# A change to a kernel

A Trainium2 kernel in Tile. Each change is traced through the code before it is run; then its result is given, and at the end why.

## The inputs

From the reference program:

~~~python
D_MODEL = 1024
BATCH = 1
SEQ = 512
DEPTH = 1
CHUNK = 64
EPS = 1e-6
POOL_WINDOWS = (2, 4, 8, 16)
POOL_WIDTH = D_MODEL
POOL_GROUP = POOL_WIDTH // len(POOL_WINDOWS)
LRU_WIDTH = D_MODEL
LRU_BLOCKS = 16
LRU_BLOCK = LRU_WIDTH // LRU_BLOCKS
CONV_WIDTH = 4
LRU_C = 8.0
SB_HEADS = 8
SB_HEAD_DIM = 128
SB_WIDTH = SB_HEADS * SB_HEAD_DIM
Q_BLOCK = 128
N_BRANCH = 3
IN_COLS = POOL_WIDTH + LRU_WIDTH + 3 * SB_WIDTH + N_BRANCH * D_MODEL
D_FF = ((8 * D_MODEL + 3 * 256 - 1) // (3 * 256)) * 256
kernel_name = "hybrid_pool_rglru_stickbreak_block"
_drawn_inputs = setup_inputs
def setup_inputs(seed: int = 0) -> dict:
    key = jax.random.key(seed)
    ks = jax.random.split(key, 24)
    f32 = jnp.float32
    nrm = lambda k, shape, s: jax.random.normal(k, shape, f32) * s
    u = jax.random.uniform(ks[13], (DEPTH, LRU_WIDTH), f32, minval=0.9, maxval=0.999)
    p = u ** (1.0 / LRU_C)
    lru_lambda = jnp.log(p) - jnp.log1p(-p)
    return {
        "x": nrm(ks[0], (BATCH, SEQ, D_MODEL), 1.0),
        "norm_mix": 1.0 + nrm(ks[1], (DEPTH, D_MODEL), 0.02),
        "w_in": nrm(ks[2], (DEPTH, D_MODEL, IN_COLS), D_MODEL ** -0.5),
        "b_gate": nrm(ks[3], (DEPTH, N_BRANCH * D_MODEL), 0.01),
        "w_pool": nrm(ks[4], (DEPTH, len(POOL_WINDOWS), POOL_GROUP, POOL_GROUP), POOL_GROUP ** -0.5),
        "pool_scale": 1.0 + nrm(ks[5], (DEPTH, POOL_WIDTH), 0.1),
        "conv_w": nrm(ks[6], (DEPTH, CONV_WIDTH, LRU_WIDTH), CONV_WIDTH ** -0.5),
        "conv_b": nrm(ks[7], (DEPTH, LRU_WIDTH), 0.01),
        "w_rg": nrm(ks[8], (DEPTH, LRU_BLOCKS, LRU_BLOCK, LRU_BLOCK), LRU_BLOCK ** -0.5),
        "b_rg": nrm(ks[9], (DEPTH, LRU_WIDTH), 0.01),
        "w_ig": nrm(ks[10], (DEPTH, LRU_BLOCKS, LRU_BLOCK, LRU_BLOCK), LRU_BLOCK ** -0.5),
        "b_ig": nrm(ks[11], (DEPTH, LRU_WIDTH), 0.01),
        "lru_lambda": lru_lambda,
        "q_norm": 1.0 + nrm(ks[14], (DEPTH, SB_HEAD_DIM), 0.02),
        "k_norm": 1.0 + nrm(ks[15], (DEPTH, SB_HEAD_DIM), 0.02),
        "w_branch": nrm(ks[16], (DEPTH, N_BRANCH, D_MODEL, D_MODEL), D_MODEL ** -0.5),
        "w_out": nrm(ks[17], (DEPTH, D_MODEL, D_MODEL), D_MODEL ** -0.5),
        "norm_ffn": 1.0 + nrm(ks[18], (DEPTH, D_MODEL), 0.02),
        "w_ffn_gate": nrm(ks[19], (DEPTH, D_MODEL, D_FF), D_MODEL ** -0.5),
        "w_ffn_up": nrm(ks[20], (DEPTH, D_MODEL, D_FF), D_MODEL ** -0.5),
        "w_ffn_down": nrm(ks[21], (DEPTH, D_FF, D_MODEL), D_FF ** -0.5),
    }
def setup_inputs(seed=0):
    import zlib
    import numpy as np
    out = dict(_drawn_inputs(seed))
    spreads = {}
    factors = {'norm_mix': 3.849,
     'b_gate': 8.0,
     'b_rg': 56.405,
     'b_ig': 48.043,
     'q_norm': 8.0,
     'k_norm': 8.0,
     'norm_ffn': 4.571,
     'conv_b': 6.204}
    for name, (base, spread) in spreads.items():
        noise = np.random.default_rng([zlib.crc32(name.encode()), seed]).standard_normal(out[name].shape)
        drawn = base * np.exp(spread * noise) if base else spread * noise
        out[name] = __import__('jax').numpy.asarray(drawn.astype(out[name].dtype))
    for name, factor in factors.items():
        out[name] = (out[name] * factor).astype(out[name].dtype)
    return out
~~~

## The kernel

This version passes the check below. Lines that stand in the diff are not repeated here, as marked.

~~~python
from contextlib import ExitStack
import concourse.bass as bass
import concourse.tile as tile
from concourse import mybir
from concourse.masks import make_identity
from concourse._compat import with_exitstack
F32 = mybir.dt.float32
F32R = mybir.dt.float32r
BF16 = mybir.dt.bfloat16
AF = mybir.ActivationFunctionType
ALU = mybir.AluOpType
AX = mybir.AxisListType
PSUM = bass.MemoryType.PSUM
P = 128
S = 512
D = 1024
KT = D // P
NS = S // P
DFF = 2816
NF = DFF // P
EPS = 1e-6
HD = 128
QSCALE = float(HD) ** -0.5
NEG = -1.0e30
VEC_SIZES = [
    ("norm_mix", 8), ("b_gate", 24), ("pool_scale", 8), ("conv_w", 32), ("conv_b", 8),
    ("b_rg", 8), ("b_ig", 8), ("lru_lambda", 8), ("q_norm", 1), ("k_norm", 1), ("norm_ffn", 8),
]
VOFF = {}
_o = 0
for _n, _s in VEC_SIZES:
# ... lines 32 to 39 stand in the diff
def layer_kernel(ctx: ExitStack, tc: tile.TileContext, x, xt, vecs, w_in, w_pool, w_rg, w_ig,
                 w_branch, w_out, w_fg, w_fu, w_fd, out):
    nc = tc.nc
    act = nc.scalar.activation
    dve = nc.vector
    cst = ctx.enter_context(tc.tile_pool(name="cst", bufs=1))
    wp = ctx.enter_context(tc.tile_pool(name="wp", bufs=3))
    mp = ctx.enter_context(tc.tile_pool(name="mp", bufs=8))
    specs = []
    def cols(ap, k0, nk, c0, nc_):
        return ap[k0 * P:(k0 + nk) * P, c0:c0 + nc_].rearrange("(k p) c -> p k c", p=P)
    def add_chunk256(key, ap, c0):
        specs.append((key + (0,), cols(ap, 0, 4, c0, 256), 4, 256))
# ... lines 53 to 59 stand in the diff
        add_chunk256(("br", br, c), w_branch[br], c * 256)
    def add_pool(g):
        add_chunk256(("pool", g), w_in, g * 256)
    def add_lru(c):
        add_chunk256(("lru", c), w_in, 1024 + c * 256)
    add_pool(0)
    add_pool(1)
    add_gate(0, 0)
    add_pool(2)
    add_gate(0, 1)
    add_pool(3)
    add_gate(0, 2)
    add_lru(0)
    add_branch(0, 0)
    add_gate(0, 3)
    for c in range(1, 4):
# ... lines 76 to 92 stand in the diff
    for c in range(4):
        add_chunk256(("out", c), w_out, c * 256)
    for c in range(NF // 2):
        add_chunk256(("fg", c), w_fg, c * 256)
        add_chunk256(("fu", c), w_fu, c * 256)
    for e in range(2):
        for k in range(NF // 2):
            specs.append((("fd", e, k), cols(w_fd, 2 * k, 2, e * 512, 512), 2, 512))
    ready = {}
    state = {"i": 0}
    def load_split(src, shape, name, hl_alloc, dma_only=False):
        raw = wp.tile(shape, F32, tag="raw", name="raw" + name)
        nc.sync.dma_start(raw, src)
        hi, lo = hl_alloc(name)
        def split():
            act(hi, raw, AF.Copy)
            dve.tensor_tensor(lo, raw, hi.bitcast(F32), ALU.subtract)
        if dma_only:
            return hi, lo, split
        split()
        return hi, lo
    def emit_next():
        i = state["i"]
        if i >= len(specs):
            return
        key, src, a, b = specs[i]
        state["i"] = i + 1
        if i == 0:
            hi = wp.tile([P, a, b], F32R, tag="whi", name="whi0")
            lo = wp.tile([P, a, b], F32R, tag="wlo", name="wlo0")
            raw = wp.tile([P, a, b], F32, tag="raw", name="raw0")
            state["first"] = lambda c: (
                nc.sync.dma_start(raw[:, c, :], src[:, c, :]),
                act(hi[:, c, :], raw[:, c, :], AF.Copy),
                dve.tensor_tensor(lo[:, c, :], raw[:, c, :], hi[:, c, :].bitcast(F32), ALU.subtract))
            ready[key] = hi, lo
            return
        ready[key] = load_split(src, [P, a, b], str(i), lambda n: (
            wp.tile([P, a, b], F32R, tag="whi", name="whi" + n),
            wp.tile([P, a, b], F32R, tag="wlo", name="wlo" + n)))
    def weights(*key):
        while key not in ready:
            emit_next()
        while len(ready) < 3 and state["i"] < len(specs):
            emit_next()
        return ready.pop(key)
    def mm3(ps, lh, ll, rh, rl, start, stop):
        nc.tensor.matmul(ps, lh, rh, start=start, stop=False)
        nc.tensor.matmul(ps, lh, rl, start=False, stop=False)
        nc.tensor.matmul(ps, ll, rh, start=False, stop=stop)
    vt = cst.tile([P, NV], F32, tag="vt", name="vt")
    nc.sync.dma_start(vt, vecs)
    def vcol(name, i=0):
        o = VOFF[name] + i
        return vt[:, o:o + 1]
    idn = cst.tile([P, P], F32, tag="idn", name="idn")
    make_identity(nc, idn)
    ones = cst.tile([P, P], F32, tag="ones", name="ones")
    nc.gpsimd.memset(ones, 1.0)
    def use_log_exp():
        if state.get("act") != "log_exp":
            tc.keep_in_program_order(nc.scalar.preload_act_table_set("natural_log_exp_and_others"))
            state["act"] = "log_exp"
    def rsqrt(y, ms, n, sfx):
        t = cst.tile([P, n], F32, tag="rsq" + sfx, name="rsq" + sfx)
        use_log_exp()
        act(t, ms, AF.Ln)
        act(t, t, AF.Exp, scale=-0.5)
        dve.tensor_tensor(y, t, t, ALU.mult)
        dve.tensor_tensor(y, y, ms, ALU.mult)
# ... lines 163 to 170 stand in the diff
        return slot(name, F32R)
    def split_hl(src, nm):
        h = slot_r(nm + "h")
        l = slot_r(nm + "l")
        act(h, src, AF.Copy)
        dve.tensor_tensor(l, src, h.bitcast(F32), ALU.subtract)
        return h, l
    bg = []
    def tick(n=1):
        for _ in range(n):
            if bg:
                bg.pop(0)()
    def chan_chunk(key, rhs, nticks=0, pool=pmm):
        pss = [pool.tile([P, S], F32, tag="mm", name="ps_" + "_".join(map(str, key)) + f"_{j}")
               for j in range(2)]
        for half in range(2):
            wh, wl = weights(*key, half)
            for j in range(2):
                for kk in range(4):
                    k = 4 * half + kk
                    cs = slice(j * P, (j + 1) * P)
                    mm3(pss[j], wh[:, kk, cs], wl[:, kk, cs], rhs[k][0], rhs[k][1],
                        k == 0, k == KT - 1)
                tick(nticks)
        return pss
    def merge(br, c, pss, gts):
        for j in range(2):
            if br == 0:
                m = mp.tile([P, S], F32, tag="m", name=f"m{c}{j}")
                dve.tensor_tensor(m, pss[j], gts[j], ALU.mult)
                merged.append(m)
            else:
                m = merged[2 * c + j]
                dve.tensor_tensor(gts[j], pss[j], gts[j], ALU.mult)
# ... lines 205 to 217 stand in the diff
        ht = []
        def make_h(k):
            hh = slot_r(f"hh{k}")
            hl = slot_r(f"hl{k}")
            gcol = vcol("norm_mix", k)
            act(hh, xts[k], AF.Copy, scale=gcol)
            dve.scalar_tensor_tensor(hl, xts[k], gcol, hh.bitcast(F32), ALU.mult, ALU.subtract)
            ht.append((hh, hl))
        emit_next()
        for k in range(4):
            if k % 2 == 0:
                state["first"](slice(k, k + 2))
            load_xt(k)
            make_h(k)
        emit_next()
        for k in range(4, KT):
            load_xt(k)
            make_h(k)
        emit_next()
        idb = cst.tile([P, P], BF16, tag="idb", name="idb")
        make_identity(nc, idb)
        mask = cst.tile([P, P], BF16, tag="mask", name="mask")
        nc.gpsimd.memset(mask, 0.0)
        nc.gpsimd.affine_select(out=mask, in_=mask, compare_op=ALU.is_gt, fill=NEG, base=0,
                                pattern=[[-1, P]], channel_multiplier=1)
        invpos = cst.tile([P, 16], F32, tag="invpos", name="invpos")
        for i in range(16):
            nc.gpsimd.memset(invpos[:, i:i + 1], 1.0 / (i + 1))
        wth = [ap1.tile([P, w], F32R, tag=f"wth{i}", name=f"wth{i}") for i, w in enumerate(WTW)]
        wtl = [ap1.tile([P, w], F32R, tag=f"wtl{i}", name=f"wtl{i}") for i, w in enumerate(WTW)]
        nc.gpsimd.memset(wth[2][:, 0:P].bitcast(F32), 0.0)
        nc.gpsimd.memset(wtl[2][:, 0:P].bitcast(F32), 0.0)
        rx16 = cst.tile([P, 16], F32, tag="rx16", name="rx16")
        rx2 = cst.tile([P, 16], F32, tag="rx2", name="rx2")
        rx = cst.tile([P, NS], F32, tag="rx", name="rx")
        rb = ap1.tile([P, S], F32, tag="rb", name="rb")
        def input_rms():
            ssq = cst.tile([P, NS, 2], F32, tag="ssqa", name="ssqa")
            ms = cst.tile([P, NS], F32, tag="msa", name="msa")
            for n, t in enumerate(staging("xs")):
                sj, ej = divmod(n, 2)
                nc.sync.dma_start(t, x[sj * P:(sj + 1) * P, ej * 512:(ej + 1) * 512])
                act(t, t, AF.Square, accum_out=ssq[:, sj, ej:ej + 1])
            dve.tensor_tensor(ms, ssq[:, :, 0], ssq[:, :, 1], ALU.add)
            dve.tensor_scalar(ms, ms, 1.0 / D, EPS, ALU.mult, ALU.add)
            rsqrt(rx, ms, NS, "a")
            bg[0:0] = [lambda: None, rms_broadcast]
        def rms_broadcast():
            ps = paux.tile([P, S], F32, tag="aux", name="rbps")
            for s in range(NS):
                dg = slot(f"dg{s}")
# ... lines 269 to 277 stand in the diff
        dve.tensor_scalar(qg, vcol("q_norm"), QSCALE, None, ALU.mult)
        lam = vt[:, VOFF["lru_lambda"]:VOFF["lru_lambda"] + 8]
        lt = [cst.tile([P, 8], F32, tag=f"lt{i}", name=f"lt{i}") for i in range(5)]
        nlam, eb, ex, s2, acc = lt
        dve.tensor_scalar(nlam, lam, -1.0, None, ALU.mult)
        dve.tensor_tensor(ex, nlam, lam, ALU.min)
        nc.gpsimd.memset(eb, 2.718281828459045)
        nc.gpsimd.tensor_tensor(ex, eb, ex, ALU.pow)
        dve.tensor_scalar(s2, ex, 2.0, None, ALU.add)
        dve.reciprocal(s2, s2)
        dve.tensor_tensor(ex, ex, s2, ALU.mult)
        dve.tensor_tensor(s2, ex, ex, ALU.mult)
        dve.tensor_scalar(acc, s2, 1.0 / 17, 1.0 / 15, ALU.mult, ALU.add)
        for n in (13, 11, 9, 7, 5, 3, 1):
            dve.tensor_tensor(acc, acc, s2, ALU.mult)
            dve.tensor_scalar(acc, acc, 1.0 / n, None, ALU.add)
        dve.tensor_tensor(acc, acc, ex, ALU.mult)
        dve.tensor_scalar(nlam, nlam, 0.0, 0.5, ALU.max, ALU.mult)
        dve.tensor_tensor(acc, acc, nlam, ALU.add)
        cpos = cst.tile([P, 8], F32, tag="cpos", name="cpos")
# ... lines 298 to 317 stand in the diff
        pool_w = {}
# ... lines 319 to 326 stand in the diff
        def evac_u(ps, name):
            u = slot(name)
            act(u, ps, AF.Copy)
            return u
        def pool_mean(g, j, u):
            w = 2 << g
            dve.tensor_tensor(u, u, rb, ALU.mult)
            prev, sh = u, 1
            while sh < w:
                nxt = slot(f"pw{g}{j}{sh}")
                dve.tensor_copy(nxt[:, 0:sh], prev[:, 0:sh])
                dve.tensor_tensor(nxt[:, sh:], prev[:, sh:], prev[:, 0:S - sh], ALU.add)
                prev = nxt
                sh *= 2
            dve.scalar_tensor_tensor(prev[:, 0:w - 1], prev[:, 0:w - 1], float(w),
                                     invpos[:, 0:w - 1], ALU.mult, ALU.mult)
            dve.scalar_tensor_tensor(u, prev, 1.0 / w, u, ALU.mult, ALU.subtract)
            ph = slot_r(f"ph{g}{j}")
            pl = slot_r(f"pl{g}{j}")
            act(ph, u, AF.Copy)
            dve.tensor_tensor(pl, u, ph.bitcast(F32), ALU.subtract)
            pool_p.setdefault(g, []).append((ph, pl))
        def pool_back(g, j):
            wh, wl = pool_w[g // 2]
            hl = pool_p[g]
            ps = paux.tile([P, S], F32, tag="aux", name=f"pps{g}{j}")
            for kk in range(2):
                k = 2 * (g % 2) + kk
                cs = slice(j * P, (j + 1) * P)
                mm3(ps, wh[:, k, cs], wl[:, k, cs], hl[kk][0], hl[kk][1], kk == 0, kk == 1)
            yh = slot_r(f"yph{g}{j}")
            yl = slot_r(f"ypl{g}{j}")
            sc = vcol("pool_scale", 2 * g + j)
            act(yh, ps, AF.Copy, scale=sc)
            dve.scalar_tensor_tensor(yl, ps, sc, yh.bitcast(F32), ALU.mult, ALU.subtract)
            ypool.append((yh, yl))
        def queue_pool_back(g):
            for j in range(2):
                bg.append(lambda j=j: pool_back(g, j))
            if g == 1:
                bg.append(lambda: load_pool_weights(1))
        def pool_chunk(g):
            pss = chan_chunk(("pool", g), ht, 1)
            us = [evac_u(pss[j], f"up{g}{j}") for j in range(2)]
            for j in range(2):
                bg.append(lambda j=j, u=us[j]: pool_mean(g, j, u))
            if g > 0:
                queue_pool_back(g - 1)
        def gate_evac(br, c, pss):
            gts = []
            for j in range(2):
                gt = slot(f"gt{br}{c}{j}")
                dve.tensor_tensor(gt, pss[j], rb, ALU.mult)
                state["act"] = "sigmoid"
                act(gt, gt, AF.Sigmoid, bias=vcol("b_gate", 8 * br + 2 * c + j))
                gts.append(gt)
            return gts
        lw = []
        def load_lru_weights():
            for nm, src in (("r", w_rg), ("i", w_ig)):
                raw = wp.tile([P, 8, P], F32, tag="raw", name="rawl" + nm)
                nc.gpsimd.memset(raw, 0.0)
                bd = src.rearrange("(t two) i j -> two i t j", two=2)
# ... lines 390 to 397 stand in the diff
        lru = {}
        def lru_conv(ct, u):
            dve.tensor_tensor(u, u, rb, ALU.mult)
            xc = slot(f"xc{ct}")
            dve.tensor_scalar(xc, u, vcol("conv_w", 24 + ct), vcol("conv_b", ct), ALU.mult, ALU.add)
            for d in range(1, 4):
                dve.scalar_tensor_tensor(xc[:, d:], u[:, 0:S - d], vcol("conv_w", 8 * (3 - d) + ct),
                                         xc[:, d:], ALU.mult, ALU.add)
            xh = slot_r(f"xch{ct}")
            xl = slot_r(f"xcl{ct}")
            act(xh, xc, AF.Copy)
            dve.tensor_tensor(xl, xc, xh.bitcast(F32), ALU.subtract)
            lru[ct] = [xc, xh, xl]
        def lru_gates(ct):
            xc, xh, xl = lru[ct]
            res = []
            for (hi, lo), bn, nm in ((lw[0], "b_rg", "r"), (lw[1], "b_ig", "i")):
                ps = paux.tile([P, S], F32, tag="aux", name=f"lg{nm}{ct}")
                mm3(ps, hi[:, ct, :], lo[:, ct, :], xh, xl, True, True)
                t = slot(f"lt{nm}{ct}")
                act(t, ps, AF.Sigmoid, bias=vcol(bn, ct))
                res.append(t)
            r, ig = res
            dve.tensor_tensor(ig, ig, xc, ALU.mult)
            lru[ct] = [r, ig]
        def lru_tanh(cts):
            state["act"] = "lru"
            for ct in cts:
                t = slot(f"th{ct}")
                act(t, lru[ct][0], AF.Tanh, scale=cpos[:, ct:ct + 1])
                lru[ct].append(t)
        def lru_exp(cts):
            for ct in cts:
                r = lru[ct][0]
                act(r, r, AF.Exp, scale=cneg[:, ct:ct + 1])
        def lru_sqrt(cts):
            for ct in cts:
                s_ = slot(f"sq{ct}")
                act(s_, lru[ct][2], AF.Sqrt)
                lru[ct].append(s_)
        ylru = {}
        def lru_scan(ct):
            e, ix, t, s_ = lru.pop(ct)
            dve.scalar_tensor_tensor(t, e, 1.0, t, ALU.add, ALU.mult)
            dve.tensor_scalar(t, t, -1.0, 1.0, ALU.mult, ALU.add)
            dve.scalar_tensor_tensor(s_, t, 1.0, s_, ALU.add, ALU.mult)
            dve.tensor_tensor(s_, s_, ix, ALU.mult)
            h = slot(f"h{ct}")
            dve.tensor_tensor_scan(h, t, s_, 0.0, ALU.mult, ALU.add)
            ylru[ct] = h
        lru_late = []
        def lru_chunk(c):
            pss = chan_chunk(("lru", c), ht, 1)
            cts = (2 * c, 2 * c + 1)
            for j in range(2):
                u = evac_u(pss[j], f"lu{c}{j}")
                bg.append(lambda ct=cts[j], u=u: lru_conv(ct, u))
            bg.extend(lru_late)
            lru_late[:] = [lambda ct=ct: lru_scan(ct) for ct in cts]
            bg.extend([lambda ct=ct: lru_gates(ct) for ct in cts])
            bg.extend([lambda f=f: f(cts) for f in (lru_tanh, lru_exp, lru_sqrt)])
        g0 = {}
        def gate0(c):
            g0[c] = gate_evac(0, c, chan_chunk(("gate", 0, c), ht, 1))
        def branch0(c):
            merge(0, c, chan_chunk(("br", 0, c), ypool, 1), g0.pop(c))
        pool_chunk(0)
        load_pool_weights(0)
        input_rms()
        pool_chunk(1)
        gate0(0)
        pool_chunk(2)
        gate0(1)
        pool_chunk(3)
        queue_pool_back(3)
        bg.append(load_lru_weights)
        gate0(2)
        lru_chunk(0)
        branch0(0)
        gate0(3)
        for c in range(1, 4):
            lru_chunk(c)
            branch0(c)
        bg.extend(lru_late)
# ... lines 482 to 547 stand in the diff
                act(A, A, AF.Exp, scale=-1.0)
                act(A, A, AF.Ln, bias=1.0)
                dve.scalar_tensor_tensor(A, zz, 0.0, A, ALU.max, ALU.add)
                for t, c0, n in ZSEG.values():
                    if t == a:
                        seg = A[:, c0:c0 + n][:, ::-1]
                        dve.tensor_tensor_scan(seg, ones[:, 0:1].to_broadcast([P, n]), seg, 0.0,
                                               ALU.mult, ALU.add)
# ... lines 556 to 562 stand in the diff
                for n, (c0, blocks) in enumerate(((0, [(i, 0) for i in range(4)]),
                                                  (0, [(i, 1) for i in range(1, 4)]),
                                                  (P, [(3, 3), (2, 2), (3, 2)]))):
                    pt = paux.tile([P, S], F32, tag="aux", name=f"pw{h}_{n}")
                    for m, (i, k) in enumerate(blocks):
                        a, zc, _ = ZSEG[i]
                        zc += k * P
                        nc.tensor.transpose(pt[:, m * P:(m + 1) * P], st["A", a][:, zc:zc + P], idn)
                    w = len(blocks) * P
                    act(wth[n][:, c0:c0 + w], pt[:, 0:w], AF.Copy)
                    dve.tensor_tensor(wtl[n][:, c0:c0 + w], pt[:, 0:w],
                                      wth[n][:, c0:c0 + w].bitcast(F32), ALU.subtract)
            def yout():
# ... lines 576 to 615 stand in the diff
        merge(2, c, chan_chunk(("br", 2, c), ysb_hl), g2[c])
        for j in range(2):
            mt.append(split_hl(merged[2 * c + j], f"mt{c}{j}"))
# ... lines 619 to 625 stand in the diff
        act(onesr, ones, AF.Copy)
        sqsum = hp.tile([P, S], F32, tag="sqsum", name="sqsum", bufs=1)
        x1 = []
        h2 = []
        for c in range(4):
            xr = []
            for j in range(2):
                t = scratch(f"xr{c}{j}")
                nc.sync.dma_start(t, xt[(2 * c + j) * P:(2 * c + j + 1) * P, :])
                xr.append(t)
            pss = chan_chunk(("out", c), mt)
            for j in range(2):
                k = 2 * c + j
                t = mp.tile([P, S], F32, tag="m", name=f"x1{k}")
                dve.tensor_tensor(t, pss[j], xr[j], ALU.add)
                x1.append(t)
                gcol = vcol("norm_ffn", k)
                hh = hp.tile([P, S], F32R, tag="h", name=f"h2h{k}")
                hl = hp.tile([P, S], F32R, tag="h", name=f"h2l{k}")
                act(hh, t, AF.Copy, scale=gcol)
                dve.scalar_tensor_tensor(hl, t, gcol, hh.bitcast(F32), ALU.mult, ALU.subtract)
                h2.append((hh, hl))
                if k == 0:
                    act(sqsum, t, AF.Square)
                else:
                    sq = scratch(f"sq2{k}")
                    act(sq, t, AF.Square)
                    dve.tensor_tensor(sqsum, sqsum, sq, ALU.add)
        rb2 = hp.tile([P, S], F32, tag="rb2", name="rb2", bufs=1)
        def rms2():
            sh = slot_r("sqh")
            sl = slot_r("sql")
            act(sh, sqsum, AF.Copy)
            dve.tensor_tensor(sl, sqsum, sh.bitcast(F32), ALU.subtract)
            ps = pp.tile([P, S], F32, tag="mm", name="ps_rms2")
            nc.tensor.matmul(ps, onesr, sh, start=True, stop=False)
            nc.tensor.matmul(ps, onesr, sl, start=False, stop=True)
            ms = scratch("ms2")
            t = scratch("rst2")
            dve.tensor_scalar(ms, ps, 1.0 / D, EPS, ALU.mult, ALU.add)
            tc.keep_in_program_order(nc.scalar.preload_act_table_set("natural_log_exp_and_others"))
            act(t, ms, AF.Ln)
            act(t, t, AF.Exp, scale=-0.5)
            dve.tensor_tensor(rb2, t, t, ALU.mult)
            dve.tensor_tensor(rb2, rb2, ms, ALU.mult)
            dve.tensor_scalar(rb2, rb2, -0.5, 1.5, ALU.mult, ALU.add)
            dve.tensor_tensor(rb2, rb2, t, ALU.mult)
        acts = []
        bg.extend([lambda: None, rms2])
        for c in range(NF // 2):
            pg = chan_chunk(("fg", c), h2, 1)
            pu = chan_chunk(("fu", c), h2, 0, pp)
            for j in range(2):
                sg = scratch(f"sg{c}{j}")
                dve.tensor_tensor(sg, pg[j], rb2, ALU.mult)
                act(sg, sg, AF.Silu)
# ... lines 682 to 688 stand in the diff
                for j in range(4):
                    cs = slice(j * P, (j + 1) * P)
                    for kk in range(2):
                        k = 2 * kc + kk
                        mm3(pss[j], wh[:, kk, cs], wl[:, kk, cs], acts[k][0], acts[k][1],
                            k == 0, k == NF - 1)
            for j in range(4):
                c = 4 * e + j
                o = scratch(f"o{c}")
                dve.tensor_tensor(o, pss[j], rb2, ALU.mult)
                dve.tensor_tensor(o, o, x1[c], ALU.add)
                nc.sync.dma_start(out[c * P:(c + 1) * P, :], o)
_INS = ["x", "xt", "vecs", "w_in", "w_pool", "w_rg", "w_ig", "w_branch", "w_out",
        "w_ffn_gate", "w_ffn_up", "w_ffn_down"]
def kernel(**inputs):
    import numpy as _np
    import concourse.bacc as _bacc
    import concourse.tile as _tile
    from concourse import mybir as _mybir
    from concourse.bass_utils import run_bass_kernel_spmd as _run
    nc = _bacc.Bacc("TRN2", target_bir_lowering=False, num_devices=1)
    lay = {n: inputs[n][0] for n in _INS if n not in ("xt", "vecs")}
    lay["xt"] = inputs["x"][0].T
    lay["vecs"] = _np.concatenate([inputs[n].reshape(-1, P) for n, _ in VEC_SIZES]).T
    arrays, args = {}, []
    for name in _INS:
        a = _np.ascontiguousarray(lay[name])
        arrays[f"in_{name}_dram"] = a
        args.append(nc.dram_tensor(f"in_{name}_dram", a.shape, _mybir.dt.from_np(a.dtype),
                                   kind="ExternalInput").ap())
    o = nc.dram_tensor("out_0_dram", (D, S), F32, kind="ExternalOutput").ap()
    with _tile.TileContext(nc) as tc:
        layer_kernel(tc, *args, o)
    r = _run(nc, [arrays], core_ids=[0])
    return _np.ascontiguousarray(r.results[0]["out_0_dram"].T)[None]
~~~

## The check

Each version is built for the chip and then run in the instruction-level simulator with its race detector on. The run must end, and the outputs must be finite and agree with the reference within bounds. A version can fail by a data race, a semaphore race, a deadlock, NaN or inf, wrong values, a read of memory that it has not written, or a refusal by the build. The simulator fills memory that was never written with NaN and refuses most reads of bytes that still belong to an earlier tile. Tile gives a tile its slot at its first write; tiles of one tag take their slots in the order in which the code first writes them, while other ready work may be reordered; a deadlock over slots is found when the kernel is built. The race detector takes semaphore waits and drains, with what follows from them, as order. Queue order serves between TensorE's matmuls and transposes, except in the row-tile case below; on another engine it does not order a compute instruction's write after an earlier compute instruction's read, whatever the distance. It also counts as data races, when nothing orders them, two engines on one PSUM bank and 32-partition quadrant, reads included; two matmuls from different row tiles of one tiling mode into one bank and quadrant; and two Pool instructions in which different Q7 cores both read or both write the same 16 partitions, the cores being counted from each operand's start partition. A wait on an engine's compute instruction covers its earlier compute instructions. Most reads of SBUF or PSUM bytes last written under another tensor's name are refused, padding included.

## Change 1, to the kernel above

~~~diff
--- before.py
+++ after.py
@@ -32,8 +32,9 @@
     VOFF[_n] = _o
     _o += _s
 NV = _o
-ZSEG = {3: (0, 0, 512), 0: (1, 0, 128), 2: (1, 128, 384), 1: (1, 512, 256)}
-ZW = (512, 768)
+ZSEG = {3: (0, 0, 512), 0: (1, 0, 128), 2: (1, 128, 384), 1: (2, 0, 256)}
+ZORDER = ((3,), (0, 2), (1,))
+ZW = (512, 512, 256)
 WTSEG = {0: (0, 0, 0), 1: (1, 0, 1), 3: (2, 0, 2), 2: (2, 256, 2)}
 WTW = (512, 384, 512)
 @with_exitstack
@@ -53,7 +54,9 @@
         specs.append((key + (1,), cols(ap, 4, 4, c0, 256), 4, 256))
     def add_qkv(g):
         for t in range(3):
-            add_chunk256(("qkv", g, t), w_in, 2048 + t * 1024 + g * 256)
+            for kp in range(4):
+                specs.append((("qkv", g, t, kp),
+                              cols(w_in, 2 * kp, 2, 2048 + t * 1024 + g * 512, 512), 2, 512))
     def add_gate(br, c):
         add_chunk256(("gate", br, c), w_in, 5120 + br * 1024 + c * 256)
     def add_branch(br, c):
@@ -76,17 +79,13 @@
         add_lru(c)
         add_branch(0, c)
     add_qkv(0)
-    for c in range(2):
+    for c in range(3):
         add_gate(1, c)
         add_branch(1, c)
     add_qkv(1)
-    for c in range(2, 4):
-        add_gate(1, c)
-        add_branch(1, c)
-    add_qkv(2)
-    add_gate(2, 0)
-    add_qkv(3)
-    for c in range(1, 4):
+    add_gate(1, 3)
+    add_branch(1, 3)
+    for c in range(4):
         add_gate(2, c)
     for c in range(4):
         add_branch(2, c)
@@ -163,8 +162,8 @@
         dve.tensor_scalar(y, y, -0.5, 1.5, ALU.mult, ALU.add)
         dve.tensor_tensor(y, y, t, ALU.mult)
     merged = []
-    sp = ctx.enter_context(tc.tile_pool(name="sp", bufs=52))
-    pmm = ctx.enter_context(tc.tile_pool(name="pmm", bufs=3, space=PSUM))
+    sp = ctx.enter_context(tc.tile_pool(name="sp", bufs=56))
+    pmm = ctx.enter_context(tc.tile_pool(name="pmm", bufs=4, space=PSUM))
     def slot(name, dt=F32):
         return sp.tile([P, S], dt, tag="s", name=name)
     def slot_r(name):
@@ -205,13 +204,11 @@
                 dve.tensor_tensor(m, m, gts[j], ALU.add)
     with ExitStack() as mix:
         ap1 = mix.enter_context(tc.tile_pool(name="ap1", bufs=1))
-        pz = mix.enter_context(tc.tile_pool(name="pz", bufs=1, space=PSUM))
+        pz = mix.enter_context(tc.tile_pool(name="pz", bufs=2, space=PSUM))
         paux = mix.enter_context(tc.tile_pool(name="paux", bufs=2, space=PSUM))
         def staging(nm):
-            a = ap1.tile([P, 4, S], F32, tag="qk", name=nm, bufs=1)
-            return [a[:, k, :] for k in range(4)] + [
-                ap1.tile([P, S], F32, tag=t, name=f"{nm}{t}{i}", bufs=2)
-                for t in ("A0", "A1") for i in range(2)]
+            ab = [ap1.tile([P, 4, S], F32, tag=t, name=nm + t) for t in ("q", "k")]
+            return [ab[k // 4][:, k % 4, :] for k in range(KT)]
         xts = staging("xt")
         def load_xt(k):
             nc.sync.dma_start(xts[k], xt[k * P:(k + 1) * P, :])
@@ -269,9 +266,8 @@
                 dve.tensor_scalar(dg[:, 0:P], idn, rx[:, s:s + 1], None, ALU.mult)
                 nc.tensor.matmul(ps[:, s * P:(s + 1) * P], ones, dg[:, 0:P], start=True, stop=True)
             dve.tensor_copy(rb, ps)
-            for t in range(2):
-                for j in range(2):
-                    dve.tensor_copy(rx16.rearrange("p (t s j) -> p t s j", t=2, j=2)[:, t, :, j], rx)
+            for j in range(4):
+                dve.tensor_copy(rx16.rearrange("p (s j) -> p s j", j=4)[:, :, j], rx)
             dve.tensor_tensor(rx2, rx16, rx16, ALU.mult)
             dve.tensor_scalar(rx2, rx2, 1.0 / HD, None, ALU.mult)
         qg = cst.tile([P, 1], F32, tag="qg", name="qg")
@@ -298,20 +294,19 @@
         cneg = cst.tile([P, 8], F32, tag="cneg", name="cneg")
         dve.tensor_scalar(cpos, acc, 8.0, None, ALU.mult)
         dve.tensor_scalar(cneg, acc, -16.0, None, ALU.mult)
-        def tok_chunk(key, nticks=0):
-            pss = [pmm.tile([P, 2, 256], F32, tag="mm", name="ps_" + "_".join(map(str, key)) + f"_{j}")
-                   for j in range(2)]
-            for half in range(2):
-                wh, wl = weights(*key, half)
-                for h in range(2):
-                    for s in (2 * h, 2 * h + 1):
-                        ts_ = slice(s * P, (s + 1) * P)
-                        for kk in range(4):
-                            k = 4 * half + kk
-                            mm3(pss[h][:, s % 2, :], ht[k][0][:, ts_], ht[k][1][:, ts_],
-                                wh[:, kk, :], wl[:, kk, :], k == 0 and s % 2 == 0,
-                                k == KT - 1 and s % 2 == 1)
-                    tick(nticks)
+        def tok_chunk(key):
+            pss = [pmm.tile([P, S], F32, tag="mm", name="ps_" + "_".join(map(str, key)) + f"_{j}")
+                   for j in range(NS)]
+            for kp in range(4):
+                wh, wl = weights(*key, kp)
+                for s in range(NS):
+                    ts_ = slice(s * P, (s + 1) * P)
+                    for kk in range(2):
+                        k = 2 * kp + kk
+                        mm3(pss[s], ht[k][0][:, ts_], ht[k][1][:, ts_], wh[:, kk, :], wl[:, kk, :],
+                            k == 0, k == KT - 1)
+                    if s % 2 == 1:
+                        tick()
             return pss
         ypool = []
         pool_p = {}
@@ -319,8 +314,8 @@
         def load_pool_weights(h):
             raw = wp.tile([P, 4, 256], F32, tag="raw", name=f"rawp{h}")
             nc.sync.dma_start(raw, w_pool[2 * h:2 * h + 2].rearrange("g (k p) c -> p (g k) c", p=P))
-            hi = ap1.tile([P, 4, 256], F32R, tag="lhr", name=f"wph{h}", bufs=1)
-            lo = ap1.tile([P, 4, 256], F32R, tag="llr", name=f"wpl{h}", bufs=1)
+            hl = ap1.tile([P, 2, 4, 256], F32R, tag="q", name=f"wphl{h}")
+            hi, lo = hl[:, 0], hl[:, 1]
             act(hi, raw, AF.Copy)
             dve.tensor_tensor(lo, raw, hi.bitcast(F32), ALU.subtract)
             pool_w[h] = (hi, lo)
@@ -390,8 +385,8 @@
                 for two in range(2):
                     q = slice(64 * two, 64 * two + 64)
                     nc.sync.dma_start(raw[q, :, q], bd[two])
-                hi = ap1.tile([P, 8, P], F32R, tag="lh" + nm, name="lh" + nm)
-                lo = ap1.tile([P, 8, P], F32R, tag="ll" + nm, name="ll" + nm)
+                hl = ap1.tile([P, 2, 8, P], F32R, tag={"r": "q", "i": "k"}[nm], name="lw" + nm)
+                hi, lo = hl[:, 0], hl[:, 1]
                 act(hi, raw, AF.Copy)
                 dve.tensor_tensor(lo, raw, hi.bitcast(F32), ALU.subtract)
                 lw.append((hi, lo))
@@ -482,66 +477,64 @@
         ysb = {}
         ysb_hl = {}
         def qkv_group(g):
-            nticks = 1
-            qk = ap1.tile([P, 2, NS, 256], F32, tag="qk", name=f"qk{g}", bufs=1)
-            ssq = ap1.tile([P, 16], F32, tag="assq", name=f"assq{g}", bufs=2)
-            rs = ap1.tile([P, 16], F32, tag="ars", name=f"ars{g}", bufs=2)
-            for t in range(2):
-                pss = tok_chunk(("qkv", g, t), nticks)
-                for h in range(2):
-                    act(qk[:, t, 2 * h:2 * h + 2, :], pss[h], AF.Copy)
-                    sq = slot(f"sq{g}{t}{h}")
-                    act(sq, qk[:, t, 2 * h:2 * h + 2, :].rearrange("p a b -> p (a b)"), AF.Square)
-                    dve.tensor_reduce(ssq[:, 8 * t + 4 * h:8 * t + 4 * h + 4],
+            qk, rss = [], []
+            for t, tag in ((0, "q"), (1, "k")):
+                tile_ = ap1.tile([P, NS, 512], F32, tag=tag, name=f"{tag}{g}")
+                ssq = ap1.tile([P, 16], F32, tag="assq", name=f"assq{g}{t}", bufs=2)
+                rs = ap1.tile([P, 16], F32, tag="ars", name=f"ars{g}{t}", bufs=4)
+                pss = tok_chunk(("qkv", g, t))
+                for s in range(NS):
+                    act(tile_[:, s, :], pss[s], AF.Copy)
+                    sq = slot(f"sq{g}{t}{s}")
+                    act(sq, tile_[:, s, :], AF.Square)
+                    dve.tensor_reduce(ssq[:, 4 * s:4 * s + 4],
                                       sq.rearrange("p (a b) -> p a b", b=HD), AX.X, ALU.add)
-            dve.tensor_tensor(ssq, ssq, rx2, ALU.mult)
-            dve.tensor_scalar(ssq, ssq, EPS, None, ALU.add)
-            rsqrt(rs, ssq, 16, f"q{g}")
-            dve.tensor_tensor(rs, rs, rx16, ALU.mult)
+                dve.tensor_tensor(ssq, ssq, rx2, ALU.mult)
+                dve.tensor_scalar(ssq, ssq, EPS, None, ALU.add)
+                rsqrt(rs, ssq, 16, f"q{g}{t}")
+                dve.tensor_tensor(rs, rs, rx16, ALU.mult)
+                qk.append(tile_)
+                rss.append(rs)
             v = []
-            queue_attention(g, qk, v, rs)
-            pss = tok_chunk(("qkv", g, 2), nticks)
-            for h in range(2):
-                vh = slot_r(f"v{g}{h}h")
-                vl = slot_r(f"v{g}{h}l")
-                for i in range(2):
-                    act(vh[:, 256 * i:256 * i + 256], pss[h][:, i, :], AF.Copy,
-                        scale=rx[:, 2 * h + i:2 * h + i + 1])
-                for i in range(2):
-                    c = slice(256 * i, 256 * i + 256)
-                    dve.scalar_tensor_tensor(vl[:, c], pss[h][:, i, :], rx[:, 2 * h + i:2 * h + i + 1],
-                                             vh[:, c].bitcast(F32), ALU.mult, ALU.subtract)
+            queue_attention(g, qk, v, rss)
+            pss = tok_chunk(("qkv", g, 2))
+            for s in range(NS):
+                vh = slot_r(f"v{g}{s}h")
+                vl = slot_r(f"v{g}{s}l")
+                rc = rx[:, s:s + 1]
+                act(vh, pss[s], AF.Copy, scale=rc)
+                dve.scalar_tensor_tensor(vl, pss[s], rc, vh.bitcast(F32), ALU.mult, ALU.subtract)
                 v.append((vh, vl))
-        def head_tasks(g, j, qk, v, rs):
-            h = 2 * g + j
+        def head_tasks(g, j, qk, v, rss):
+            h = 4 * g + j
+            hd = slice(j * HD, (j + 1) * HD)
             st = {}
             def scale():
                 for t in range(2):
-                    blk = qk[:, t, :, j * HD:(j + 1) * HD]
-                    r = rs.rearrange("p (t s j) -> p t s j", t=2, j=2)[:, t, :, j:j + 1]
+                    blk = qk[t][:, :, hd]
+                    r = rss[t].rearrange("p (s j) -> p s j", j=4)[:, :, j:j + 1]
                     dve.tensor_tensor(blk, blk, r.to_broadcast([P, NS, HD]), ALU.mult)
             def trans():
                 for t, gcol in ((0, qg), (1, vcol("k_norm"))):
                     pt = paux.tile([P, S], F32, tag="aux", name=f"pq{h}{t}")
                     for s in range(NS):
-                        nc.tensor.transpose(pt[:, s * P:(s + 1) * P],
-                                            qk[:, t, s, j * HD:(j + 1) * HD], idn)
+                        nc.tensor.transpose(pt[:, s * P:(s + 1) * P], qk[t][:, s, hd], idn)
                     a = slot_r(f"qkh{h}{t}")
                     b = slot_r(f"qkl{h}{t}")
                     act(a, pt, AF.Copy, scale=gcol)
                     dve.scalar_tensor_tensor(b, pt, gcol, a.bitcast(F32), ALU.mult, ALU.subtract)
                     st[t] = (a, b)
             def scores(a):
-                z = pz.tile([P, 512 * (a + 1)], F32, tag=f"z{a}", name=f"z{h}_{a}")
+                z = pz.tile([P, S], F32, tag="z", name=f"z{h}_{a}")
                 qh, ql = st[0]
                 kh, kl = st[1]
-                for i in ((3,), (0, 2, 1))[a]:
+                for i in ZORDER[a]:
                     _, c0, n = ZSEG[i]
                     ii = slice(i * P, (i + 1) * P)
                     w = max(n, 256)
                     mm3(z[:, c0:c0 + w], qh[:, ii], ql[:, ii], kh[:, 0:w], kl[:, 0:w], True, False)
                     nc.tensor.matmul(z[:, c0 + n - P:c0 + n], idb, mask, start=False, stop=True)
-                A = ap1.tile([P, ZW[a]], F32, tag=f"A{a}", name=f"A{h}_{a}", bufs=2)
+                A = ap1.tile([P, S], F32, tag="A", name=f"A{h}_{a}", bufs=5)[:, 0:ZW[a]]
                 zz = z[:, 0:ZW[a]]
                 act(A, zz, AF.Abs)
                 use_log_exp()
@@ -556,7 +549,7 @@
                 dve.tensor_tensor(A, zz, A, ALU.subtract)
                 st["A", a] = A
             def expw():
-                for a in range(2):
+                for a in range(3):
                     A = st["A", a]
                     act(A, A, AF.Exp)
             def wtrans():
@@ -576,40 +569,41 @@
                 ps = paux.tile([P, S], F32, tag="aux", name=f"py{h}")
                 for n, k in enumerate((0, 1, 2, 3)):
                     t, c0, q0 = WTSEG[k]
-                    vh, vl = v[k // 2]
-                    vs = slice((k % 2) * 256 + j * HD, (k % 2) * 256 + (j + 1) * HD)
+                    vh, vl = v[k]
                     ws = slice(c0, c0 + (4 - q0) * P)
-                    mm3(ps[:, q0 * P:], vh[:, vs], vl[:, vs], wth[t][:, ws], wtl[t][:, ws],
+                    mm3(ps[:, q0 * P:], vh[:, hd], vl[:, hd], wth[t][:, ws], wtl[t][:, ws],
                         n == 0, n == 3)
-                if g < 2:
+                if g == 0:
                     y = slot(f"ysb{h}")
                     dve.tensor_copy(y, ps)
                     ysb[h] = y
                 else:
                     ysb_hl[h] = split_hl(ps, f"ys{h}")
-            return scale, trans, lambda: scores(0), lambda: scores(1), expw, wtrans, yout
+            return (scale, trans, lambda: scores(0), lambda: scores(1), lambda: scores(2), expw,
+                    wtrans, yout)
         def queue_attention(g, *qkv):
-            a, b = head_tasks(g, 0, *qkv), head_tasks(g, 1, *qkv)
-            nop = lambda: None
-            bg.extend([nop, a[0], b[0], a[1], a[2], a[3], b[1], a[4], b[2], a[5], b[3], a[6],
-                       nop, b[4], nop, b[5], nop, b[6]])
+            at = (0, 1, 2, 3, 4, 6, 7, 9)
+            period = 6
+            todo = {}
+            for j in range(4):
+                for p, f in zip(at, head_tasks(g, j, *qkv)):
+                    todo.setdefault(period * j + p, []).append(f)
+            bg.append(lambda: None)
+            for p in range(max(todo) + 1):
+                bg.append(lambda fs=todo.get(p, ()): [f() for f in fs])
         def gate_branch(br, cs):
             for c in cs:
                 gts = gate_evac(br, c, chan_chunk(("gate", br, c), ht, 1))
                 merge(br, c, chan_chunk(("br", br, c), ylru_hl, 1), gts)
         qkv_group(0)
         ylru_hl = [split_hl(ylru.pop(ct), f"yl{ct}") for ct in range(KT)]
-        gate_branch(1, (0, 1))
+        gate_branch(1, (0, 1, 2))
         qkv_group(1)
-        gate_branch(1, (2, 3))
-        qkv_group(2)
-        def gate2(c, n=1):
-            return gate_evac(2, c, chan_chunk(("gate", 2, c), ht, n))
-        g2 = [gate2(0)]
+        gate_branch(1, (3,))
+        g2 = [gate_evac(2, c, chan_chunk(("gate", 2, c), ht, 1)) for c in range(3)]
         for h in range(4):
             bg.append(lambda h=h: ysb_hl.update({h: split_hl(ysb.pop(h), f"ys{h}")}))
-        qkv_group(3)
-        g2 += [gate2(1), gate2(2, 2), gate2(3, 2)]
+        g2.append(gate_evac(2, 3, chan_chunk(("gate", 2, 3), ht, 2)))
         tick(len(bg))
     mt = []
     for c in range(4):
@@ -619,7 +613,7 @@
     with ExitStack() as ffn:
         hp = ffn.enter_context(tc.tile_pool(name="hp", bufs=16))
         tp = ffn.enter_context(tc.tile_pool(name="tp", bufs=6))
-        pp = ffn.enter_context(tc.tile_pool(name="pp", bufs=5, space=PSUM))
+        pp = ffn.enter_context(tc.tile_pool(name="pp", bufs=4, space=PSUM))
         def scratch(name):
             return tp.tile([P, S], F32, tag="t", name=name)
         onesr = cst.tile([P, P], F32R, tag="onesr", name="onesr")
@@ -682,7 +676,7 @@
                 dve.tensor_tensor(sg, sg, pu[j], ALU.mult)
                 acts.append(split_hl(sg, f"a{c}{j}"))
         for e in range(2):
-            pss = [(pmm if e == 1 and j < 3 else pp).tile([P, S], F32, tag="mm", name=f"pd{e}{j}")
+            pss = [(pmm if e == 1 else pp).tile([P, S], F32, tag="mm", name=f"pd{e}{j}")
                    for j in range(4)]
             for kc in range(NF // 2):
                 wh, wl = weights("fd", e, kc)
~~~

### Trace

1. Hunks in order.
 - `ZSEG`/`ZORDER`/`ZW`: three score tiles of 512, 512 and 256 columns.
 - `add_qkv` and the queue order: two groups of 512 columns, twelve specs `[P, 2, 512]` each, and a new gate/branch order.
 - `sp` goes from 52 to 56 bufs, `pmm` from 3 to 4 banks.
 - `pz` becomes one tag with 2 bufs. `staging` takes tags `q` and `k`, 8192 B each.
 - `rx16` layout becomes (s j).
 - `tok_chunk` uses four banks.
 - Pool weights move to tag `q`, LRU weights to tags `q` and `k`.
 - `qkv_group`, `head_tasks` and `queue_attention` handle four heads per group. `A` has 5 bufs and `ars` 4.
 - The call order changes, `pp` goes from 5 to 4, and `pd` for `e == 1` comes wholly from `pmm`.

2. Spec order against consumption. The calls are `qkv_group(0)`, then gate/branch 1 for c=0,1,2, `qkv_group(1)`, gate/branch 1 for c=3, and gate 2 for c=0..3. The specs are added in that order. `weights(*key, kp)` with key `("qkv", g, t)` gives `("qkv", g, t, kp)`, matching the spec. The tile is 2*512*4 = 4096 B, the size of `[P, 4, 256]`, so the `raw`, `whi` and `wlo` slots do not grow. The columns are 2048 + t*1024 + g*512, so g=1, t=2 ends at 5120, where the gates begin.

3. PSUM. In the mix phase, `pmm` 4 + `pz` 2 + `paux` 2 = 8 banks. In the FFN phase, `pmm` 4 + `pp` 4 = 8. `tok_chunk` writes 512 fp32 = 2048 B per tile, one bank, with `start` at k == 0 on the first matmul only. That gives one group per bank.

4. Scores in one bank. For a=1, i=0 has c0=0, n=128, w=256: `start=True` writes columns 0..255, then the mask matmul goes to 0..127. Then i=2 has c0=128, n=384 and starts again over 128..511, after i=0 is complete. The overwrite of columns 128..255 is intended, because i=0 needs only 0..127. For a=2, n=256 and everything lies in 0..255. Does clearing the bits harm i=0? Its data stays, and no matmul adds to it later.

5. `rx16` now holds rx[s] at 4*s+j, and `ssq[:, 4*s:4*s+4]` uses the same order. `rss[t].rearrange("p (s j) -> p s j", j=4)` matches. `v[k]` with `hd` picks head j of token block k. The layouts agree.

6. SBUF in the mix phase, bytes per partition.
 - `ap1`: `q` 8192, `k` 8192, `A` 5*2048 = 10240, `wth`/`wtl` 2*(2048+1536+2048) = 11264, `rb` 2048, `assq` 128, `ars` 256. Sum 40320.
 - `wp`: 3 tags * 3 * 4096 = 36864. `mp`: 8*2048 = 16384. `sp`: 56*2048 = 114688.
 - `cst`: `vt` 114*4 = 456, `idn` 512, `ones` 512, `onesr` 512, `idb` and `mask` 512, the small ones about 900. Roughly 3400.
 - Total about 211660, against about 208 KiB. It fits by about 1200 B.

7. SBUF in the FFN phase. `sp`, `wp`, `mp` and `cst` were entered on `ctx`, so they stay open; only `ap1` closes.
 - `hp`: tag `h` 16*2048 = 32768, `sqsum` 2048, `rb2` 2048. Sum 36864.
 - `tp`: 6*2048 = 12288.
 - Total: 36864 + 16384 + 114688 + 36864 + 12288 = 217088 before `cst`, about 220490 with it.
 The Trainium skill's SBUF page gives 224 KiB active less 16 KiB of descriptor scratch, about 208 KiB usable = 212992. The overrun is about 7500 B. Does the same sum clear the version before? There `sp` was 52*2048 = 106496, so the total was about 212300, which fits by under 700 B. The four extra slots add 8192 B, and the FFN hunk takes back only a PSUM bank. `hp` and `tp` stand as context with 16 and 6. No SBUF pool shrinks in that phase, so the space fails.

8. Tag `q`, one slot. The first writes in code order are `xtq`, then `wphl0` in `load_pool_weights(0)`, then `xsq` in `input_rms()`, since the calls read `pool_chunk(0)`, `load_pool_weights(0)`, `input_rms()`. Can `wphl0` be released before `xsq` is written? Its readers are `pool_back(0, j)` and `pool_back(1, j)`. They read `pool_p[g]`, made in `pool_mean` after `dve.tensor_tensor(u, u, rb, ALU.mult)`. `rb` comes from `rms_broadcast`, which reads `rx`, which comes from `ssq`, which comes from `act(t, t, AF.Square, ...)` on the `xs` tiles. So `xsq` waits for `wphl0`'s readers, and those readers wait for `xsq`. Before the change the weights had the separate tags `lhr` and `llr`. This is a certain cycle over slots.

9. Later use of `q` and `k`. `lwr` takes `q` after `wphl1`. `load_lru_weights` is queued behind `queue_pool_back(3)`, so the last readers of `wphl1` precede it in code. `q0` then waits for the last `lru_gates`; these read no `q0` data. No further cycle there.

10. `A` with 5 bufs. A head writes three tiles at positions 2, 3 and 4 and reads them last in `wtrans` at 7. The next head starts 6 later, with its scores at 8, 9 and 10. At most three are live, so five slots suffice. `pz` tiles are read out by `A = zz - A` within each `scores` call.

11. Operands. Transposes write fp32 to PSUM from fp32 slices. The `mm3` matmuls take F32R slices at partition 0. GpSimd is given no PSUM operand. No rule is broken by the new operands.

12. Weighing. Two faults are certain on every schedule and both surface at build: the FFN pools exceed SBUF by about 7.5 KB, and the single `q` slot forms a cycle. The space sum follows from pool sizes alone, while the cycle needs the scheduler to run out of ready work. Which check the builder makes first is not settled by the printed lines. The forecast is a refusal for lack of space, with the slot deadlock as the close alternative; a pass is very unlikely.

Verdict before the run: the build refuses it (chance of passing: 3 in 100).

### Result

The version was refused by the build.

~~~text
ValueError: Not enough space for pool "tp" with 12 kb per partition, max_allocated=0 in MemoryType.SB. There was 4.5625 kb per partition left
  Pool allocated at kernel.py:615
  line 715, in kernel: layer_kernel(tc, *args, o)
~~~

## Trying a fix

Step 7 found the space fault: pool "tp" wants 12 kb and finds 4.5625, so 7.4375 kb are missing. Raising `sp` from 52 to 56 costs 8 kb; restoring 52 supplies them. Step 8's cycle on tag `q` would come next, so `xsq` must be written before `wphl0`.

~~~diff
--- before.py
+++ after.py
@@ -163,5 +163,5 @@
         dve.tensor_tensor(y, y, t, ALU.mult)
     merged = []
-    sp = ctx.enter_context(tc.tile_pool(name="sp", bufs=56))
+    sp = ctx.enter_context(tc.tile_pool(name="sp", bufs=52))
     pmm = ctx.enter_context(tc.tile_pool(name="pmm", bufs=4, space=PSUM))
     def slot(name, dt=F32):
@@ -458,6 +458,6 @@
             merge(0, c, chan_chunk(("br", 0, c), ypool, 1), g0.pop(c))
         pool_chunk(0)
+        input_rms()
         load_pool_weights(0)
-        input_rms()
         pool_chunk(1)
         gate0(0)
~~~

The FFN phase then has 0.5625 kb to spare, and the swap costs no bytes: `wphl0` waits only for the squares of `xsq`. The new risk is the slot count. At the third head of group 1, `ht` 16, `ylru_hl` 16, `ysb` 4, `v` 8, one split output 2, gates 2 and query/key halves 4 make exactly 52. The LRU phase also peaks at 52. In program order both fit without a spare, so a miscount could give a deadlock. Chance of passing: 84 in 100.

The patched version passed the check.

The run confirms that the two edits together build, finish and give right values; they were not run on a chip. The patch cures the shortage and gives up the four extra `sp` slots. `tp` at `bufs=2` would also fit, since the code needs two of its tiles at once, but that was not run. The swap was not tested alone, so the cycle on `q` and the count of 52 rest on the code.

## Why change 1 failed

The rule comes from the message: a pool must fit in the bytes per partition that the other open pools leave. `sp`, `wp`, `mp` and `cst` are entered on `ctx`, so what is added to them is also paid in the FFN phase. Before the change, `sp` at 52 slots left `tp` 576 B to spare.

The second rule comes from the code: on a tag with one slot, a tile's readers may not need data from a tile written later under that tag. Separate tags `lhr` and `llr` kept the pool weights clear of this before the change.

On a chip. The build refuses this version, so no program exists and nothing reaches a chip.

The trace in hindsight. Step 7 decided it: it summed the FFN pools and found an overrun of about 7500 B against the true 7616 B. Its `cst` figure of about 3400 B was an estimate.

Step 8's second fault, `wphl0` written before `xsq` on the one-slot tag `q`, follows from the code but was never seen in a run, since the build stopped first. The patched version does not have it: `load_pool_weights(0)` stands after `input_rms()`.

Step 12 left open which refusal comes first. The result settles that the space check does.

To carry over. When a change adds slots to a pool that stays open into a later phase, sum every pool open in that phase too, in bytes, and not only the phase for which the slots were added. When buffers are merged under a one-slot tag, check that no earlier tile's readers depend on a later tile's data.
